# A change to a kernel

A Trainium2 kernel in raw Bass. Each change is traced through the code before it is run; then its result is given, and at the end why.

## The inputs

From the reference program:

~~~python
D_MODEL = 1024
BATCH = 1
SEQ = 1024
DEPTH = 1
D_MIX = D_MODEL
RET_HEADS = 8
RET_HEAD_DIM = 64
RET_WIDTH = RET_HEADS * RET_HEAD_DIM
RET_CHUNK = 128
ROPE_BASE = 10000.0
DSA_HEADS = 8
DSA_HEAD_DIM = 64
DSA_WIDTH = DSA_HEADS * DSA_HEAD_DIM
DSA_LATENT = 128
IDX_HEADS = 8
IDX_DIM = 64
IDX_TOPK_MAX = 256
Q_BLOCK = 128
PLE_DIM = 256
D_FF = -(-8 * D_MODEL // (3 * 256)) * 256
EPS = 1e-6
IN_COLS = 4 * RET_WIDTH + DSA_WIDTH + DSA_LATENT + IDX_HEADS * IDX_DIM + IDX_DIM + IDX_HEADS
kernel_name = "hymba_style_retention_dsa_hybrid"
_drawn_inputs = setup_inputs
def setup_inputs(seed: int = 0) -> dict:
    key = jax.random.key(seed)
    ks = jax.random.split(key, 24)
    f32 = jnp.float32
    def nrm(k, shape, fan_in):
        return jax.random.normal(k, shape, f32) * (fan_in ** -0.5)
    def gain(k, shape):
        return 1.0 + 0.02 * jax.random.normal(k, shape, f32)
    def bias(k, shape):
        return 0.02 * jax.random.normal(k, shape, f32)
    L = DEPTH
    x = jax.random.normal(ks[0], (BATCH, SEQ, D_MODEL), f32)
    p = jax.random.normal(ks[1], (DEPTH, BATCH, SEQ, PLE_DIM), f32)
    offsets = jax.random.randint(ks[2], (BATCH, 1), 0, 1024, dtype=jnp.int32)
    positions = offsets + jnp.arange(SEQ, dtype=jnp.int32)[None, :]
    return {
        "x": x,
        "p": p,
        "positions": positions,
        "pre_mix_g": gain(ks[3], (L, D_MODEL)),
        "w_in": nrm(ks[4], (L, D_MODEL, IN_COLS), D_MODEL),
        "ret_norm_g": gain(ks[5], (L, RET_HEADS, RET_HEAD_DIM)),
        "ret_norm_b": bias(ks[6], (L, RET_HEADS, RET_HEAD_DIM)),
        "kv_norm_g": gain(ks[7], (L, DSA_LATENT)),
        "idx_k_norm_g": gain(ks[8], (L, IDX_DIM)),
        "idx_k_norm_b": bias(ks[9], (L, IDX_DIM)),
        "w_uk": nrm(ks[10], (L, DSA_HEADS, DSA_HEAD_DIM, DSA_LATENT), DSA_HEAD_DIM),
        "w_uv": nrm(ks[11], (L, DSA_HEADS, DSA_LATENT, DSA_HEAD_DIM), DSA_LATENT),
        "w_out": nrm(ks[12], (L, D_MIX, D_MODEL), D_MIX),
        "post_mix_g": gain(ks[13], (L, D_MODEL)),
        "pre_ffn_g": gain(ks[14], (L, D_MODEL)),
        "w_ffn_gate": nrm(ks[15], (L, D_MODEL, D_FF), D_MODEL),
        "w_ffn_up": nrm(ks[16], (L, D_MODEL, D_FF), D_MODEL),
        "w_ffn_down": nrm(ks[17], (L, D_FF, D_MODEL), D_FF),
        "post_ffn_g": gain(ks[18], (L, D_MODEL)),
        "w_ple_up": nrm(ks[19], (L, PLE_DIM, D_MODEL), PLE_DIM),
        "w_ple_gate": nrm(ks[20], (L, D_MODEL, D_MODEL), D_MODEL),
        "ple_norm_g": gain(ks[21], (L, D_MODEL)),
    }
def setup_inputs(seed=0):
    import zlib
    import numpy as np
    out = dict(_drawn_inputs(seed))
    spreads = {}
    factors = {'ret_norm_g': 20.082,
     'ret_norm_b': 19.814,
     'kv_norm_g': 5.943,
     'idx_k_norm_g': 3.347,
     'idx_k_norm_b': 3.91,
     'post_mix_g': 3.679,
     'pre_ffn_g': 3.819,
     'post_ffn_g': 19.524,
     'ple_norm_g': 23.85}
    for name, (base, spread) in spreads.items():
        noise = np.random.default_rng([zlib.crc32(name.encode()), seed]).standard_normal(out[name].shape)
        drawn = base * np.exp(spread * noise) if base else spread * noise
        out[name] = __import__('jax').numpy.asarray(drawn.astype(out[name].dtype))
    for name, factor in factors.items():
        out[name] = (out[name] * factor).astype(out[name].dtype)
    return out
~~~

## The kernel

This version passes the check below. Parts that the changes do not touch are left out, as marked.

~~~python
from contextlib import ExitStack
import numpy as np
import concourse.bass as bass
from concourse import mybir
F32 = mybir.dt.float32
F32R = mybir.dt.float32r
I32 = mybir.dt.int32
ALU = mybir.AluOpType
ACT = mybir.ActivationFunctionType
AX = mybir.AxisListType
P = 128
S = 1024
D = 1024
RT = S // P
KT = D // P
H = 8
HD = 64
NP = H // 2
# ... lines 19 to 24 left out
SMALL = P + HD + H
RW = 640
RV, RG_ = 2 * P, 4 * P
# ... lines 28 to 31 left out
ROUNDS = TOPK // 8
UNROLL = 8
TWO_PI = 2.0 * np.pi
MAGIC = 12582912.0
PI_CAP = 3.1415925
# ... lines 37 to 49 stand in the diff
    c2 = float(np.float32(np.round(c2 * 2.0 ** 20) / 2.0 ** 20))
# ... lines 51 to 57 stand in the diff
    kb = 1024
    def sb(name, shape, at, dt=F32):
# ... lines 60 to 67 stand in the diff
    IKB = sb("ikb", [P, HD], 2.5)
    INV = sb("inv", [P, 32], 2.75)
    COS = sb("cos", [P, RT, 32], 3)
    SIN = sb("sin", [P, RT, 32], 4)
    RT2 = sb("rt2", [P, 256], 5)
# ... lines 73 to 78 stand in the diff
    for name, n in (("ss0", 8), ("v0", 8), ("rs0", 8), ("half", 16), ("ssn", 16), ("vn", 16), ("rsn", 16),
                    ("mu", 8), ("pos", 8), ("sum", 16), ("rsum", 16), ("nmax", 4), ("ssm", 8), ("vm", 8),
                    ("rsm", 8), ("ssf", 8), ("vf", 8), ("rsf", 8)):
        cols[name] = SML[:, at:at + n]
        at += n
# ... lines 84 to 92 left out
    AQ = sb("aq", [P, NP, S], 148)
# ... lines 94 to 102 left out
    NXM = sb("nxm", [P, RT, HD], 184)
    KN = sb("kn", [P, RT, P], 186)
    KH = sb("kh", [P, S], 192.5, F32R)
    KL = sb("kl", [P, S], 196.5, F32R)
    AC = sb("ac", [P, RT, SMALL], 200.5)
# ... lines 108 to 117 stand in the diff
    Y = sb("y", [P, RT, P], 12)
    RG = sb("rg", [P, 512], 16)
    RB = sb("rb", [P, 512], 18)
    YRT = [sb(f"yrt{i}", [P, S], a) for i, a in enumerate((168, 192.5, 196.5, 200.5))]
    WO = sb("wo", [P, KT, D], 76)
# ... lines 123 to 133 left out
    YDT = sb("ydt", [P, NP, P], 134)
# ... lines 135 to 137 left out
    FTH = [sb(f"fth{i}", [P, KT, 512], a, F32R) for i, a in enumerate((148, 44))]
    FTL = sb("ftl", [P, KT, S], 12, F32R)
    WR0 = [sb(f"wrf{j}", [P, KT, P], a) for j, a in enumerate((72, 108))]
    RAWS = [sb(f"raws{i}", [P, 2, KT, P], a) for i, a in enumerate((60, 164))]
# ... lines 142 to 144 left out
    GH = [sb(f"gh{i}", [P, KT, P], a, F32R) for i, a in enumerate((68, 108))]
    GL = [sb(f"gl{i}", [P, KT, P], a, F32R) for i, a in enumerate((60, 164))]
    UH = [sb(f"uh{i}", [P, 4, P], a, F32R) for i, a in enumerate((72, 136))]
    UL = [sb(f"ul{i}", [P, 4, P], a, F32R) for i, a in enumerate((66, 170))]
# ... lines 149 to 158 left out
    HBP = [sb(f"hbp{i}", [P, 2, 512], a) for i, a in enumerate((136, 108))]
    HBX = sb("hbx", [P, 4, S], 12)
    HB = [[HBX[:, 2 * j:2 * j + 2, 512:S] for j in range(2)],
# ... lines 162 to 165 left out
    RWA = [sb(f"ra{i}", [P, 512], a[0]) for i, a in enumerate(RING)]
    RWB = [sb(f"rb{i}", [P, 512], a[1]) for i, a in enumerate(RING)]
    AL = [sb(f"al{i}", [P, 512], a[0], F32R) for i, a in enumerate(RING)]
    BL = [sb(f"bl{i}", [P, 512], a[1], F32R) for i, a in enumerate(RING)]
    AH = [sb(f"ah{i}", [P, 512], a[2], F32R) for i, a in enumerate(RING)]
    BH = [sb(f"bh{i}", [P, 512], a[3], F32R) for i, a in enumerate(RING)]
    FO = sb("fo", [P, 2, RT, 512], 12)
# ... lines 173 to 182 left out
    XS = [[sb(f"xs{i}{j}", [P, 512], a) for j, a in enumerate(b)] for i, b in enumerate(((164, 166), (10, 74)))]
    X2H = [sb(f"x2h{i}", [P, KT, P], a, F32R) for i, a in enumerate((180, 196))]
    X2L = [sb(f"x2l{i}", [P, KT, P], a, F32R) for i, a in enumerate((184, 200))]
# ... lines 186 to 189 left out
    JK2 = sb("jk2", [P, 512], 204)
    JF = sb("jf", [P, D], 6)
    SMF = sb("smf", [P, 64], 206.25)
    PS = ctx.enter_context(nc.psum_tensor("ps", [P, 8 * 512], F32))
    def bank(i, n=512):
# ... lines 195 to 201 stand in the diff
        v_out load_cd load_tab load_pos load_const load_gin load_gain load_wuk load_wo
        load_retg load_pn st_x1""".split()
    s = {n: sem(n) for n in names}
    load_x = [sem(f"load_x{i}") for i in range(RT)]
    load_raw = [sem(f"load_raw{i}") for i in range(8)]
# ... lines 207 to 217 left out
    def pair(j, n=1024):
        return PS[:, 1024 * j:1024 * j + n]
# ... lines 220 to 237 left out
    def rounds_beside(t):
        b, h = divmod(t, H)
        return ROUND_HEADS[:BESIDE.get(b, 0)].count(h)
    HALF = (slice(0, HD), slice(HD, P))
    def query_cols(g):
        return slice(0, 512 - B0 * P) if g < KT + 4 else slice(512 - B0 * P, S - B0 * P)
    KEYS_AT = KT + 5
# ... lines 245 to 251 stand in the diff
    YR_STEP = {1: NP - 2, 9: NP - 1}
    def at_block(t, lag):
        b, h = divmod(t - lag, H)
        return b if h == H - 1 and 0 <= b < RT else None
    def ret_pair_due(n):
        hp, r = divmod(n - YR_LAG, RT)
        return hp - 2 if r == 0 and 2 <= hp < NP else None
    def at_half(t, lag):
        g, h = divmod(t - lag, 4)
        return g if h == 3 and 0 <= g < 2 * RT else None
    def ql_due(t):
        b, h = divmod(t + 4, H)
# ... lines 264 to 280 left out
    tp_at = {u: n for n, u in enumerate(tp_use)}
# ... lines 282 to 285 left out
    ROWS_IN_TURN = (4, 5, 6, 7, 0, 1, 2, 3)
# ... lines 287 to 346 left out
    def _(sp):
# ... lines 348 to 350 left out
        def proj_weights(n):
            c, k = divmod(n, KT)
# ... lines 353 to 360 left out
            elif c == 0:
                sp.dma_start(dst[:, 0:P], w[:, C_AC:C_AC + P]).then_inc(sm, 16)
                sp.dma_start(dst[:, P:SMALL], w[:, C_IK:C_IK + HD + H]).then_inc(sm, 16)
            elif c == 6:
                sp.dma_start(dst[:, :], w[:, C_AQ:C_AQ + 512]).then_inc(sm, 16)
            else:
                src = w[:, 0:4 * 512].rearrange("p (g c) -> p g c", g=4)[:, :, (c - 2) * P:(c - 1) * P]
                sp.dma_start(dst[:, :].rearrange("p (g c) -> p g c", g=4), src).then_inc(sm, 16)
        def store_retention(n):
            hp, r = divmod(n, RT)
            sp.wait_ge(s["p_rot"], n + 1)
            sp.dma_start(ret_dram[hp, r * P:(r + 1) * P, :], STG[n % 2][:, :]).then_inc(st_ret[n % 2], 16)
# ... lines 373 to 378 stand in the diff
        for n in range(4, KT):
            proj_weights(n)
        for r in range(2, 5):
            sp.dma_start(XN[r][:, :], x_t[:, r, :]).then_inc(load_x[r], 16)
        with nc.allow_non_contiguous_dma(reason="1024 positions, once"):
            sp.dma_start(POSI[:, :], positions[0].rearrange("(r p) -> p r", p=P)).then_inc(s["load_pos"], 16)
        sp.dma_start(INV[:, :], inv_freq).then_inc(s["load_pos"], 16)
# ... lines 386 to 390 left out
        for g in range(-4, LAST):
            if g + 12 < LAST:
                proj_weights(g + 12)
            if 0 <= g - 17 < NP * RT:
                store_retention(g - 17)
        sp.wait_ge(s["t_unit"], 6 * RT)
        for hp in range(NP):
            for i in range(2):
# ... lines 399 to 405 stand in the diff
                    sp.wait_ge(s["a_silu"], hp - 1)
                    sp.wait_ge(s["t_ro"], RT * (hp - 2) + (half + 1) * RT // 2)
                sp.dma_start(RP[hp % 2][:, rows, :], ret_dram[hp].rearrange("(r p) c -> p r c", p=P)[:, rows, :])\
                  .then_inc(load_rp[hp % 2][half], 16)
# ... lines 410 to 414 left out
        sp.wait_ge(s["p_zero"], 6)
        for h in range(H):
            j = HD * (h % 2)
            sp.dma_start(WUK[j:j + HD, h, :], w_uk[0, h]).then_inc(s["load_wuk"], 16)
            sp.dma_start(WUV[:, h, j:j + HD], w_uv[0, h]).then_inc(s["load_wuk"], 16)
        sp.wait_ge(s["v_y"], NP)
# ... lines 421 to 424 left out
        def gate_up(g):
            for j, w in enumerate((w_ffn_gate, w_ffn_up)):
                src = w[0].rearrange("(k p) f -> p k f", p=P)[:, :, tile_of(g) * P:(tile_of(g) + 1) * P]
                sp.dma_start(RAWS[g % 2][:, j, :, :], src).then_inc(load_wr[g % 2], 16)
        for b in range(RT):
            if b == RT - 2:
                sp.wait_ge(s["t_lg"], (RT - 1) * H)
                for j, w in enumerate((w_ffn_gate, w_ffn_up)):
# ... lines 433 to 438 left out
            sp.dma_start(x1_dram[b * P:(b + 1) * P, :], XR[b % 2][:, :]).then_inc(s["st_x1"], 16)
# ... lines 440 to 459 left out
        def down(n):
# ... lines 461 to 475 left out
            src = h_dram[phi + i][:, half, :] if kind == "h" else hs_dram[phi, i][:, half, :]
            sp.dma_start(RWA[n % DRING][:, :], src).then_inc(load_dr[n % DRING], 16)
            kind, i, dh = DOWN_COLS[m]
            if kind == "w":
                src = w_ffn_down[0, (phi + i) * P:(phi + i + 1) * P, dh * 512:(dh + 1) * 512]
            else:
                src = wt_dram[phi, i]
            sp.dma_start(RWB[n % DRING][:, :], src).then_inc(load_dr[n % DRING], 16)
# ... lines 484 to 498 left out
        for n in range(DRING, DSTEPS):
            down(n)
            if n == 7:
                sp.dma_start(WUR[:, :, :], w_ple_up[0].rearrange("(k p) d -> p k d", p=P)).then_inc(load_wg[0], 16)
# ... lines 503 to 505 left out
            if n in GATE_STEP:
                k = GATE_STEP.index(n)
                sp.dma_start(WGR[:, k, 1, :], w_ple_gate[0, k * P:(k + 1) * P, :]).then_inc(load_wg[k % 2], 16)
# ... lines 509 to 524 left out
    def _(pe):
# ... lines 526 to 556 left out
        def unit(g):
# ... lines 558 to 566 left out
            for k in range(KT):
# ... lines 568 to 571 left out
                if c in (1, 6):
                    m, half = u % 4, u // 4
                    cs, rs = slice(m * P, (m + 1) * P), slice(half * 512 + 512 - unit_width(g), (half + 1) * 512)
                    last = mm3(o, hi[:, k, cs], lo[:, k, cs], XTH[:, k, rs], XTL[:, k, rs], k == 0, k == KT - 1)
                else:
                    rs = slice(u * P, (u + 1) * P)
                    last = mm3(o, XTH[:, k, rs], XTL[:, k, rs], hi[:, k, 0:width(c)], lo[:, k, 0:width(c)],
# ... lines 579 to 589 left out
        def pair_bank(n):
            hp, r = divmod(n, RT)
# ... lines 592 to 595 left out
            if n >= 2:
                pe.wait_ge(s["a_rb"], n - 1)
            if ret_pair_due(n - RAHEAD - 1) is not None:
                pe.wait_ge(s["a_yrt"], ret_pair_due(n - RAHEAD - 1) + 1)
            rp, o = RP[hp % 2], bank(n % 2)
# ... lines 601 to 608 stand in the diff
            pe.wait_ge(s["a_rb"], n + 1)
            if n >= 2:
                pe.wait_ge(s["a_st"], n - 1)
            for h in range(2):
                j = slice(HD * h, HD * h + HD)
                qk = QKT[hp % 2]
                m = pe.matmul(bank(2 + 2 * (n % 2) + h, P), qk[j, r, P:2 * P], qk[j, r, 0:P],
                              start=True, stop=True)
            m.then_inc(s["t_sc"], 1)
# ... lines 618 to 633 stand in the diff
            pe.wait_ge(s["v_y"], hp + 1)
            pe.wait_ge(s["a_rb"], min((hp + 2) * RT + YR_LAG + RAHEAD + 1, NP * RT))
            for r in range(RT):
                m = pe.transpose(pair(0)[:, r * P:(r + 1) * P], Y[:, r, :], ID)
# ... lines 638 to 650 stand in the diff
            if tp_at[use] >= 1:
                pe.wait_ge(s["a_tp"], tp_at[use])
        def ms_free(use):
            a, v = ms_read(ms_at[use])
            if a:
# ... lines 656 to 658 left out
        def latent_queries(b, half):
            ms_free(("ql", b, half))
            for hh in range(4):
                h = 4 * half + hh
                m = pe.matmul(bank(7)[:, hh * P:(hh + 1) * P], WUK[:, h, :], AQ[:, h // 2, b * P:(b + 1) * P],
                              start=True, stop=True)
            m.then_inc(s["t_ms"], 1)
        def logits(t):
            b, h = divmod(t, H)
# ... lines 668 to 674 left out
            for k0 in range(0, keys, 512):
                k1 = min(k0 + 512, keys)
                m = pe.matmul(pair(t % 2)[:, k0:k1], QL[b % 2][:, h, :], CKVT[:, k0:k1], start=True, stop=True)
# ... lines 678 to 706 left out
        def pair_outputs_transposes(hp):
            pe.wait_ge(s["v_y"], hp + 1)
# ... lines 709 to 712 left out
            if hp < NP - 1:
                pe.wait_ge(s["t_tp"], tp_at[("yr", hp)] + 1)
                pe.sem_inc(s["t_yr"], 1)
        def out_projection(b, part):
# ... lines 717 to 720 left out
            for k in range(part * NP, (part + 1) * NP):
                src = YRT[k][:, b * P:(b + 1) * P] if k < NP else YDT[:, k - NP, :]
# ... lines 723 to 733 left out
        pe.wait_ge(s["a_yrt"], NP - 2)
        pe.wait_ge(s["a_rb"], NP * RT)
# ... lines 736 to 740 left out
        pe.wait_ge(s["a_o"], NP * RT)
# ... lines 742 to 856 left out
        def down(n):
# ... lines 858 to 860 left out
            for r in (0, 2, 1, 3) if n == 0 else range(4):
                if phi == 0:
                    down_bank_free(m, r)
                rs = slice(r * P, (r + 1) * P)
# ... lines 865 to 868 left out
        def x2_transposes(i):
# ... lines 870 to 874 left out
            for k in range(KT):
                src = FO[:, k // 4, ROWS_IN_TURN[i], k % 4 * P:(k % 4 + 1) * P]
# ... lines 877 to 892 left out
        def embed(i):
# ... lines 894 to 900 left out
            rs = slice(r * P, (r + 1) * P)
# ... lines 902 to 916 left out
    def _(act):
        sc = nc.scalar
        def square(r):
# ... lines 920 to 922 left out
            sc.activation(pair(3), XN[r][:, :], ACT.Square, accum_out=cols["ss0"][:, r:r + 1]).then_inc(s["a_sq"], 1)
        def x_hi(r):
            act.wait_ge(s["t_xt"], r + 1)
            sc.copy(XTH[:, :, r * P:(r + 1) * P], pair(1 + r % 2).rearrange("p (k c) -> p k c", k=KT))\
              .then_inc(s["a_xh"], 1)
        def w_hi(n):
            c, k = divmod(n, KT)
# ... lines 930 to 933 left out
            sc.copy(WBH[c % 2][:, k, 0:w], RAW[raw_slot(n)][:, 0:w]).then_inc(s["a_whi"], 1)
        def evacuate(g):
            c, u = divmod(g, KT)
            act.wait_ge(s["t_unit"], g + 1)
            o = bank(g % 2)
            m, half = u % 4, u // 4
            if c == 1:
                for h, j in enumerate(HALF):
                    ins = sc.copy(QS[j, 2 * m + h, query_cols(g)], bank(g % 2, unit_width(g))[j, :])
            elif c == 6:
                ins = sc.copy(AQ[:, m, half * 512:(half + 1) * 512], o)
            elif c == 0:
                ins = sc.copy(AC[:, u, :], o[:, 0:SMALL])
            else:
# ... lines 948 to 957 stand in the diff
                ins = sc.copy(STG[n % 2][:, RG_:RG_ + P], o[:, 3 * P:4 * P])
            ins.then_inc(s["a_ev"], 1)
        for r in range(RT + 5):
            if r < RT:
# ... lines 962 to 974 left out
        for g in range(KT, 2 * KT):
            w_hi(g + KT)
            evacuate(g)
            if g == KEYS_AT:
                act.wait_ge(s["t_nt"], 1)
                sc.copy(KH[:, :], pair(1)).then_inc(s["a_kh"], 1)
        def relu_scores(n):
            o = pair(1 + n % 2, (B0 + n // H + 1) * P)
# ... lines 983 to 986 left out
                relu_scores(n)
            if g + KT < LAST:
                w_hi(g + KT)
            evacuate(g)
# ... lines 991 to 1011 stand in the diff
            if hp >= 2:
                act.wait_ge(s["v_y"], hp - 1)
            sc.activation(SGR[hp % 2][:, :, :], RP[hp % 2][:, :, RG_:RG_ + P], ACT.Silu).then_inc(s["a_silu"], 1)
        def read_ret(hp):
            if hp == 0:
                for i in range(2):
                    act.wait_ge(st_ret[i], 16 * 4 * NP)
            act.wait_ge(s["t_yr"], hp + 1)
# ... lines 1020 to 1032 stand in the diff
                read_ret(ret_pair_due(n))
        def read_queries(b, half):
            n = ms_at[("ql", b, half)]
            act.wait_ge(s["t_ms"], n + 1)
            if b >= 2:
                act.wait_ge(s["t_lg"], H * (b - 1))
            sc.mul(QL[b % 2][:, 4 * half:4 * half + 4, :], bank(7).rearrange("p (h c) -> p h c", h=4), HD ** -0.5)\
              .then_inc(s["a_ms"], 1)
        def exponent(t):
            b, h = divmod(t, H)
# ... lines 1043 to 1050 left out
        def read_probs(t):
# ... lines 1052 to 1055 left out
            sc.copy(PT[t % 2][:, 0:keys], pair(2, keys)).then_inc(s["a_tp"], 1)
        def read_latent(g):
# ... lines 1058 to 1060 left out
            sc.copy(OTS[g % 2][:, :], bank(6)).then_inc(s["a_ots"], 1)
        def read_y(b):
# ... lines 1063 to 1065 left out
            sc.copy(YDT[:, :, :], bank(7).rearrange("p (k c) -> p k c", k=NP)).then_inc(s["a_ms"], 1)
        def read_mix(b):
# ... lines 1068 to 1070 left out
            sc.copy(MXS[:, :], pair(2)).then_inc(s["a_tp"], 1)
# ... lines 1072 to 1081 left out
        def read_ffn_rows(b):
            act.wait_ge(s["t_tp"], tp_at[("ft", b)] + 1)
            sc.copy(FTR[:, :, b * P:(b + 1) * P], pair(2).rearrange("p (k c) -> p k c", k=KT)).then_inc(s["a_tp"], 1)
        def rows_hi(half, k):
            sc.copy(FTH[half][:, k, :], FTR[:, k, half * 512:(half + 1) * 512]).then_inc(s["a_fth"], 1)
        def second_gate_hi():
# ... lines 1088 to 1090 left out
            sc.copy(WH[1][:, :, :, :], RAWS[1][:, :, :, :]).then_inc(s["a_gh"], 1)
        def sum_rows_hi(i):
# ... lines 1093 to 1099 left out
            sc.copy(TH[i][:, :, :], TS[i][:, :, :]).then_inc(s["a_fth"], 1)
        def weights_hi(g, part):
            slot = g % 2
            if part == 0:
# ... lines 1104 to 1111 left out
                sc.copy(GH[slot][:, :, :], RAWS[slot][:, 0, :, :]).then_inc(s["a_gh"], 1)
            elif part == 1:
# ... lines 1114 to 1118 left out
                sc.copy(SSH[slot][:, :, :, :], SS[slot][:, :, :, :]).then_inc(s["a_gh"], 1)
            else:
# ... lines 1121 to 1127 left out
                sc.copy(UH[slot][:, :, :], RAWS[slot][:, 1, 4:KT, :]).then_inc(s["a_gh"], 1)
        def silu_gate(f, half):
# ... lines 1130 to 1133 left out
            sc.activation(SG[half][:, :], bank(4 * f + 2 * half), ACT.Silu).then_inc(s["a_sg"], 1)
        def first_term(g):
# ... lines 1136 to 1138 left out
            sc.copy(S1B[:, :], bank(g % 2)).then_inc(s["a_sg"], 1)
        def silu_first(g):
            act.wait_ge(s["t_gu"], gu_at(g, 2))
            act.wait_ge(s["v_ht"], ev_at[("h1", g - 1)] if g > G0 else 4)
            sc.activation(SG[0][:, :], bank(g % 2), ACT.Silu).then_inc(s["a_sg"], 1)
# ... lines 1144 to 1152 left out
        sc.copy(CKVT[:, :], pair(0)).then_inc(s["a_nt"], 1)
        read_queries(0, 0)
        read_queries(0, 1)
        for t in range(STEPS + TAIL):
# ... lines 1157 to 1170 left out
            if t in YR_STEP:
                act.wait_ge(s["t_tp"], tp_at[("yr", YR_STEP[t])] + 1)
                sc.copy(YRT[YR_STEP[t]][:, :], pair(2)).then_inc(s["a_tp"], 1)
# ... lines 1174 to 1204 left out
        def down_hi(n):
# ... lines 1206 to 1214 left out
            sc.copy(AH[i][:, :], RWA[i][:, :]).then_inc(s["a_dhh"], 1)
            sc.copy(BH[i][:, :], RWB[i][:, :]).then_inc(s["a_dhh"], 1)
        def store_hidden(g):
            phi, j = divmod(g, 2)
            act.wait_ge(s["v_ht"], ev_at[("hidden", g, 1) if g < 2 else ("h2", g)])
            src = HBP[j][:, :, :] if phi == 0 else HB[phi % 2][j]
            act.dma_start(h_dram[tile_of(g)], src).then_inc(st_h[phi % 2], 16)
# ... lines 1222 to 1252 left out
        def square_into(use, src, col):
# ... lines 1254 to 1256 left out
            sc.activation(junk[:, :], src, ACT.Square, accum_out=SMF[:, col:col + 1]).then_inc(s["a_sqs"], 1)
# ... lines 1258 to 1267 left out
        def read_product(m, r):
# ... lines 1269 to 1271 left out
            sc.copy(FO[:, 0, 4 + r if m == 1 else r, :], bank(r)).then_inc(s["a_fo"], 1)
        def x2_hi(i):
# ... lines 1274 to 1278 left out
            sc.copy(X2H[i % 2][:, :, :], pair(2 + i % 2).rearrange("p (k c) -> p k c", k=KT)).then_inc(s["a_x2h"], 1)
        for n in range(4, DSTEPS):
# ... lines 1281 to 1285 left out
            if n == 10:
                act.wait_ge(load_wg[0], 16)
                sc.copy(WUH[:, :, :], WUR[:, :, :]).then_inc(s["a_wgh"], 1)
            if n in (14, 15):
                act.wait_ge(s["load_pn"], 16)
                act.wait_ge(s["move_wt"], wt_stored(FH - 2))
                sc.copy(PTH[:, n - 14, :], PTR[:, n - 14, :]).then_inc(s["a_pth"], 1)
# ... lines 1293 to 1301 left out
            if n - 3 in GATE_STEP:
                k = GATE_STEP.index(n - 3)
                act.wait_ge(load_wg[k % 2], 16 * (k // 2 + 2 - k % 2))
                sc.copy(WG[:, k, 0, :], WGR[:, k, 1, :]).then_inc(s["a_wgh"], 1)
# ... lines 1306 to 1309 left out
        for i in range(RT):
# ... lines 1311 to 1315 left out
            sc.activation(SGG[:, :], pair(0), ACT.Sigmoid).then_inc(s["a_sig"], 1)
# ... lines 1317 to 1321 left out
    def _(dve):
        v = nc.vector
        made = [0]
        def link(ins):
            made[0] += 1
            ins.then_inc(s["v_link"], 1)
            dve.wait_ge(s["v_link"], made[0])
# ... lines 1329 to 1334 left out
        def x_lo(r):
            dve.wait_ge(s["a_xh"], r + 1)
            rs = slice(r * P, (r + 1) * P)
            v.tensor_tensor(XTL[:, :, rs], pair(1 + r % 2).rearrange("p (k c) -> p k c", k=KT),
                            XTH[:, :, rs].bitcast(F32), ALU.subtract).then_inc(s["v_xl"], 1)
        def query_lo(g):
            dve.wait_ge(s["a_ev"], g + 1)
            for h, (j, i) in enumerate(zip(HALF, HALF[::-1])):
                q = QS[:, 2 * (g % 4) + h, query_cols(g)]
                ins = v.tensor_tensor(q[i, :], bank(g % 2, unit_width(g))[j, :], q[j, :].bitcast(F32), ALU.subtract)
# ... lines 1345 to 1348 left out
            link(v.tensor_copy(cols["pos"], POSI[:, :]))
            inv_b = INV[:, :].unsqueeze(1).to_broadcast([P, RT, 32])
            link(v.tensor_tensor(ANG[:, :, :], cols["pos"].unsqueeze(2).to_broadcast([P, RT, 32]), inv_b, ALU.mult))
# ... lines 1352 to 1378 left out
        def key_norms(step):
# ... lines 1380 to 1400 left out
            elif step == 4:
                v.tensor_tensor(KN[:, :, 0:HD], NXM[:, :, :], rows(IKB, HD), ALU.add)
                v.tensor_tensor(KN[:, :, HD:P], NXM[:, :, :], rows(IKB, HD), ALU.add).then_inc(s["v_kn"], 1)
# ... lines 1404 to 1406 left out
            elif step == 6:
                dve.wait_ge(s["a_kh"], 1)
                v.tensor_tensor(KL[:, :], pair(1), KH[:, :].bitcast(F32), ALU.subtract).then_inc(s["v_kl"], 1)
# ... lines 1410 to 1412 left out
        def add_head(n):
# ... lines 1414 to 1416 left out
            if h:
                dve.wait_ge(s["v_acc"], n)
                ins = v.scalar_tensor_tensor(sc_b, o, WI[:, b, h:h + 1], sc_b, ALU.mult, ALU.add)
# ... lines 1420 to 1454 left out
        def ret_center(hp):
# ... lines 1456 to 1459 left out
            dve.wait_ge(s["a_o"], RT * (hp + 1))
# ... lines 1461 to 1465 left out
            v.tensor_scalar(cols["vn"], cols["ssn"], 1.0 / HD, EPS, ALU.mult, ALU.add).then_inc(s["v_lnv"], 1)
        def ret_scale(hp, step):
            o = O[hp % 2][:, :, :]
            gain = (RG, RB)[step == 2][:, hp * P:(hp + 1) * P].unsqueeze(1).to_broadcast([P, RT, P])
            if step == 0:
                dve.wait_ge(s["p_lnr"], hp + 1)
# ... lines 1472 to 1475 left out
            else:
                dve.wait_ge(s["a_silu"], hp + 1)
                if hp >= 1:
                    dve.wait_ge(s["t_yr"], hp)
                v.tensor_tensor(Y[:, :, :], o, SGR[hp % 2][:, :, :], ALU.mult).then_inc(s["v_y"], 1)
# ... lines 1481 to 1486 left out
        for hp in range(NP - 1):
# ... lines 1488 to 1526 left out
        def add_mix(b):
            dve.wait_ge(load_xr[b % 2], 16 * (b // 2 + 1))
            v.tensor_tensor(XR[b % 2][:, :], XR[b % 2][:, :], MXS[:, :], ALU.add).then_inc(s["v_x1"], 1)
# ... lines 1530 to 1535 left out
        def rows_lo(half, k):
            rs = slice(half * 512, (half + 1) * 512)
# ... lines 1538 to 1546 left out
        def first_gate_lo():
            dve.wait_ge(s["a_gh"], 1)
            for j in range(2):
                ins = v.tensor_tensor(WL[0][:, j, :, :], WR0[j][:, :, :], WH[0][:, j, :, :].bitcast(F32), ALU.subtract)
# ... lines 1551 to 1560 left out
        def sum_row(i, part):
            if i == 1 and part < 2:
# ... lines 1563 to 1569 left out
                ins = v.tensor_tensor(TS[1][:, :, cs], second_rows(K0, cs), FTH[0][:, K0, cs].bitcast(F32), ALU.subtract)
            elif i == 1:
                dve.wait_ge(s["v_ts"], 3)
                ins = v.tensor_tensor(TS[1][:, :, :], TS[1][:, :, :], FTL[:, K0, 0:512].bitcast(F32), ALU.subtract)
            elif i == 3:
                cs = (EARLY_COLS, LATE_COLS)[part]
                ins = v.tensor_tensor(TS[3][:, :, cs], second_rows(K1, cs), second_rows(K0, cs), ALU.subtract)
            elif i == 2:
                dve.wait_ge(s["v_ts"], 4)
                ins = v.tensor_tensor(TS[2][:, :, :], second_rows(K1, slice(0, 512)), TS[1][:, :, :], ALU.subtract)
            elif part == 0:
                dve.wait_ge(s["v_ts"], 6)
                ins = v.tensor_tensor(TS[4][:, :, :], FTH[0][:, K1, :].bitcast(F32), TS[2][:, :, :], ALU.subtract)
            else:
                dve.wait_ge(s["v_ts"], 7)
                ins = v.tensor_tensor(TS[4][:, :, :], TS[4][:, :, :], FTL[:, K1, 0:512].bitcast(F32), ALU.add)
# ... lines 1586 to 1591 left out
        def weight_sums(g):
# ... lines 1593 to 1601 left out
            v.tensor_tensor(ss[:, 0, :, :], a21, a22, ALU.add).then_inc(s["v_ws"], 1)
# ... lines 1603 to 1617 left out
        def row_half(name, g):
# ... lines 1619 to 1621 left out
            if name == "u2":
# ... lines 1623 to 1626 left out
                ins = v.tensor_tensor(u2, c, s1, ALU.add)
            elif name == "u3":
# ... lines 1629 to 1634 left out
                ins = v.tensor_tensor(U3B[:, :], c, s1, ALU.add)
            elif name == "c22":
# ... lines 1637 to 1639 left out
                ins = v.tensor_tensor(hb2, b, U3B[:, :], ALU.add)
            elif name == "c21":
                dve.wait_ge(s["t_gu"], gu_at(g, 4))
                ins = v.tensor_tensor(hb1, c, s1, ALU.add)
            elif name == "h1":
                after("c21", g)
                dve.wait_ge(s["a_sg"], sg_at[("sg1", g)])
                ins = v.tensor_tensor(hb1, hb1, SG[0][:, :], ALU.mult)
            elif name == "c12":
                dve.wait_ge(s["t_gu"], gu_at(g, 3))
                after("u2", g)
                ins = v.tensor_tensor(u2, b, u2, ALU.add)
            else:
                dve.wait_ge(s["a_sg"], sg_at[("sg2", g)])
                after("c22", g)
                ins = v.tensor_tensor(hb2, hb2, u2, ALU.mult)
# ... lines 1656 to 1712 left out
        def row_sums(phi):
# ... lines 1714 to 1719 left out
            v.tensor_tensor(o[1][:, 1, :], a[0][:, 1, :], a[1][:, 1, :], ALU.add).then_inc(s["v_hs"], 1)
# ... lines 1721 to 1768 left out
        def read_sum(m, r):
# ... lines 1770 to 1785 left out
            v.tensor_tensor(dst, o, other, ALU.add).then_inc(s["v_fo"], 1)
# ... lines 1787 to 1792 left out
        def make_x2(i):
# ... lines 1794 to 1798 left out
            for dh in range(2):
# ... lines 1800 to 1802 left out
                ins = v.tensor_tensor(half, half, XS[i % 2][dh][:, :], ALU.add)
# ... lines 1804 to 1842 left out
        for i in range(RT):
# ... lines 1844 to 1849 left out
            v.tensor_tensor(UU[i % 2][:, :], pair(1), SGG[:, :], ALU.mult).then_inc(s["v_u"], 1)
# ... lines 1851 to 1865 left out
    def _(pool):
        g_ = nc.gpsimd
        made = [0]
        def link(ins):
            made[0] += 1
            ins.then_inc(s["p_link"], 1)
            pool.wait_ge(s["p_link"], made[0])
# ... lines 1873 to 1891 left out
        g_.affine_select(out=TRI[:, P:2 * P], in_=TRI[:, P:2 * P], compare_op=ALU.is_ge, fill=MASKED, base=0,
                         pattern=[[-1, P]], channel_multiplier=1).then_inc(s["p_tri"], 1)
# ... lines 1894 to 1899 left out
        for i in range(2):
            g_.memset(STG[i][:, RV:RG_], 0.0).then_inc(s["p_zero"], 1)
        def causal(b):
            pool.wait_ge(s["v_acc"], H * (b - B0 + 1))
            diag = SC[b - B0][:, b * P:(b + 1) * P]
            g_.affine_select(out=diag, in_=diag, compare_op=ALU.is_ge, fill=NONCAUSAL, base=0,
                             pattern=[[-1, P]], channel_multiplier=1).then_inc(s["p_caus"], 1)
        def rotate(n):
            r = n % RT
            st = STG[n % 2]
# ... lines 1910 to 1914 left out
            x8 = st[:, 0:256].rearrange("p (g c) -> p g c", c=32)
            x4, a4, b4 = (a.rearrange("p (g a c) -> p g a c", a=2, c=32) for a in (st[:, 0:256], RT1[:, :], RT2[:, :]))
            cos8 = COS[:, r, :].unsqueeze(1).to_broadcast([P, 8, 32])
            sin4 = SIN[:, r, :].unsqueeze(1).to_broadcast([P, 4, 32])
            g_.tensor_tensor(RT1[:, :].rearrange("p (g c) -> p g c", c=32), x8, cos8, ALU.mult)
            g_.tensor_tensor(b4[:, :, 0, :], x4[:, :, 1, :], sin4, ALU.mult)
            link(g_.tensor_tensor(b4[:, :, 1, :], x4[:, :, 0, :], sin4, ALU.mult))
            g_.tensor_tensor(x4[:, :, 0, :], a4[:, :, 0, :], b4[:, :, 0, :], ALU.subtract)
            g_.tensor_tensor(x4[:, :, 1, :], a4[:, :, 1, :], b4[:, :, 1, :], ALU.add).then_inc(s["p_rot"], 1)
        for g in range(2 * KT, LAST):
            if g + KT < LAST:
                w_lo(g + KT)
            if g < 6 * KT:
                rotate(g - 2 * KT)
# ... lines 1929 to 1961 stand in the diff
                rsqrt(cols["rsn"], cols["vn"]).then_inc(s["p_lnr"], 1)
            if n == (NP - 1) * RT + 1:
                pool.wait_ge(s["t_ro"], (NP - 1) * RT)
                g_.memset(WUK[:, :, :], 0.0).then_inc(s["p_zero"], 1)
                g_.memset(WUV[:, :, :], 0.0).then_inc(s["p_zero"], 1)
        pool.wait_ge(s["v_lnv"], NP)
        rsqrt(cols["rsn"], cols["vn"]).then_inc(s["p_lnr"], 1)
# ... lines 1969 to 1986 left out
_INS = ["x", "p", "positions", "pre_mix_g", "w_in", "ret_norm_g", "ret_norm_b", "kv_norm_g", "idx_k_norm_g",
        "idx_k_norm_b", "w_uk", "w_uv", "w_out", "post_mix_g", "pre_ffn_g", "w_ffn_gate", "w_ffn_up",
        "w_ffn_down", "post_ffn_g", "w_ple_up", "w_ple_gate", "ple_norm_g"]
def kernel(**inputs):
    import concourse.bacc as bacc
# ... lines 1992 to 1999 stand in the diff
        arrays[f"in_{name}"] = a
        args.append(nc.dram_tensor(f"in_{name}", a.shape, mybir.dt.from_np(a.dtype), kind="ExternalInput").ap())
    args.append(nc.dram_tensor("out_0", (1, S, D), F32, kind="ExternalOutput").ap())
    args.append(nc.dram_tensor("x1_rows", (S, D), F32, kind="Internal").ap())
    args.append(nc.dram_tensor("ret_rows", (NP, S, RW), F32, kind="Internal").ap())
# ... lines 2005 to 2010 left out
~~~

## The check

Each version is built for the chip and then run in the instruction-level simulator with its race detector on. The run must end, and the outputs must be finite and agree with the reference within bounds. A version can fail by a data race, a semaphore race, a deadlock, NaN or inf, wrong values, a read of memory that it has not written, or a refusal by the build. The simulator fills memory that was never written with NaN and refuses most reads of bytes that still belong to an earlier tile.

## Change 1, to the kernel above

~~~diff
--- before.py
+++ after.py
@@ -37,13 +37,9 @@
 def shape_tables():
     inv_freq = (1.0 / (10000.0 ** (np.arange(0, HD, 2, dtype=np.float64) / HD))).astype(np.float32)
     g = 1.0 - 2.0 ** (-5.0 - np.arange(H, dtype=np.float64))
-    i = np.arange(P, dtype=np.float64)[:, None]
-    q_scale = g[None, :] ** (i + 1.0)
-    k_scale = g[None, :] ** (-(i + 1.0)) * HD ** -0.5
-    small = np.concatenate([q_scale, k_scale, np.eye(P)], axis=1).astype(np.float32)
-    same_head = np.kron(np.eye(2), np.ones((HD, HD)))
-    chunk_decay = same_head[:, None, :] * np.repeat((g ** P).reshape(NP, 2), HD, axis=1)[None]
-    return np.tile(inv_freq, (P, 1)), small, chunk_decay.astype(np.float32)
+    pos = np.arange(P, dtype=np.float64)[:, None, None] + 1.0 + P * (np.arange(RT) - RT // 2)[None, :, None]
+    scales = np.concatenate([g ** pos, g ** -pos * HD ** -0.5], axis=2).astype(np.float32)
+    return np.tile(inv_freq, (P, 1)), np.eye(P, dtype=np.float32), scales
 def cody_waite():
     c1 = 6.28125
     c2 = float(np.float32(TWO_PI - c1))
@@ -51,7 +47,7 @@
     return c1, c2, float(np.float32(TWO_PI - c1 - c2))
 def build(nc, x, p, positions, pre_mix_g, w_in, ret_norm_g, ret_norm_b, kv_norm_g, idx_k_norm_g,
           idx_k_norm_b, w_uk, w_uv, w_out, post_mix_g, pre_ffn_g, w_ffn_gate, w_ffn_up, w_ffn_down,
-          post_ffn_g, w_ple_up, w_ple_gate, ple_norm_g, inv_freq, small_tab, decay_tab, out, x1_dram, ret_dram,
+          post_ffn_g, w_ple_up, w_ple_gate, ple_norm_g, inv_freq, small_tab, scale_tab, out, x1_dram, ret_dram,
           h_dram, hs_dram, wt_dram):
     ctx = ExitStack()
     base = 16512
@@ -60,8 +56,8 @@
         return nc.alloc_sbuf_tensor_at(name, shape, dt, offset=base + int(at * kb))
     def sem(name):
         return nc.alloc_semaphore(name)
-    TAB = sb("tab", [P, 2 * H + P], 0)
-    QSC, KSC, ID = TAB[:, 0:H], TAB[:, H:2 * H], TAB[:, 2 * H:]
+    TAB = sb("tab", [P, P], 0)
+    ID = TAB[:, :]
     SML = sb("sml", [P, 256], 0.75)
     KVG = sb("kvg", [P, P], 1.75)
     IKG = sb("ikg", [P, HD], 2.25)
@@ -73,6 +69,7 @@
     TRI = sb("tri", [P, 2 * P], 6)
     WI = sb("wi", [P, RT, H], 7)
     M8 = sb("m8", [P, 8], 7.25)
+    SCL = sb("scl", [P, RT, 2 * H], 7.5)
     POSI = sb("posi", [P, RT], 7.3125, I32)
     cols = {}
     at = 0
@@ -108,10 +105,9 @@
     STG = [sb(f"stg{i}", [P, RW], 200.5 + 2.5 * i) for i in range(2)]
     RT1 = sb("rt1", [P, 256], 205.5)
     RP = [sb(f"rp{i}", [P, RT, RW], 108 + 20 * i) for i in range(2)]
-    QKT = [sb("qkt0", [P, RT, 384], 60), sb("qkt1", [P, RT, 384], 24)]
-    ST = [sb(f"st{i}", [P, 256], 36 + i) for i in range(2)]
+    QKT = [sb("qkt0", [P, RT, 256], 60), sb("qkt1", [P, RT, 256], 24)]
+    ST = [sb(f"st{i}", [P, 256], 36 + i) for i in range(3)]
     RST = [sb("rst0", [P, RT, P], 72), sb("rst1", [P, RT, P], 54)]
-    CD = sb("cd", [P, NP, P], 38)
     O = [sb(f"o{i}", [P, RT, P], 42 + 4 * i) for i in range(2)]
     SGR = [sb("sgr0", [P, RT, P], 50), sb("sgr1", [P, RT, P], 172)]
     PT1 = sb("pt1", [P, RT, P], 20)
@@ -195,7 +191,7 @@
         return PS[:, 512 * i:512 * i + n]
     names = """a_sq v_var p_rs v_xn t_xt a_xh v_xl v_ang a_trig a_whi v_qlo a_kh v_kl p_wlo t_unit a_ev
         v_link p_link v_nrm p_nrs v_kn v_ac t_nt a_nt t_ix a_rl v_acc p_caus v_mask p_tri p_rot
-        t_rb a_rb p_rst t_sc a_st p_st t_ro a_o a_silu p_zero v_lnv p_lnr v_y t_yr a_yrt
+        t_rb a_rb t_sc a_st p_st t_ro a_o a_silu p_zero v_lnv p_lnr v_y t_yr a_yrt
         t_lg v_lm a_ex t_tp a_tp t_pv a_ots t_ms a_ms v_ms a_mss v_mv p_mr v_x1 a_fss v_fv p_fr v_fn
         a_fth v_ftl v_ts v_tl v_ws v_hs v_wt move_wt a_gh v_gl t_gu a_sg v_ht a_dhh v_dhl t_dn a_fo v_fo
         a_wgh v_wgl a_pth v_ptl a_sqs v_wv p_wr v_x2 t_x2 a_x2h v_x2l t_gt t_em a_sig v_u v_uv p_ur
@@ -245,7 +241,7 @@
     LAST = NCH * KT
     YR_LAG = 3
     RAHEAD = 3
-    SAHEAD = 2
+    RO_LAG = 2
     STEPS = RT * H
     ADD_LAG, SQ_LAG, FV_LAG, FN_LAG, FT_LAG = 7, 8, 9, 10, 11
     TAIL = FT_LAG + 1
@@ -373,6 +369,7 @@
         sp.dma_start(XN[0][:, :], x_t[:, 0, :]).then_inc(load_x[0], 16)
         row_gain(GIN, pre_mix_g, "load_gin")
         sp.dma_start(TAB[:, :], small_tab).then_inc(s["load_tab"], 16)
+        sp.dma_start(SCL[:, :, :], scale_tab).then_inc(s["load_cd"], 16)
         for n in range(4):
             proj_weights(n)
         sp.dma_start(XN[1][:, :], x_t[:, 1, :]).then_inc(load_x[1], 16)
@@ -399,7 +396,6 @@
                 sp.wait_ge(st_ret[i], 16 * 4 * (hp + 1))
             if hp == 1:
                 sp.wait_ge(s["t_unit"], LAST)
-                sp.dma_start(CD[:, :, :], decay_tab).then_inc(s["load_cd"], 16)
             for half in range(2):
                 rows = slice(half * RT // 2, (half + 1) * RT // 2)
                 if hp >= 2:
@@ -601,8 +597,10 @@
             pe.transpose(o[:, 0:P], rp[:, r, 0:P], ID)
             m = pe.transpose(o[:, P:2 * P], rp[:, r, P:2 * P], ID)
             if r < RT - 1:
+                if n >= 1:
+                    pe.wait_ge(s["a_rb"], n)
                 v01 = rp[:, r, RV:RV + 384].rearrange("p (h c) -> p h c", h=2)[:, :, 0:HD]
-                m = pe.matmul(o[:, 2 * P:3 * P], rp[:, r, P:2 * P], v01, start=True, stop=True)
+                m = pe.matmul(bank(7, P), rp[:, r, P:2 * P], v01, start=(r == 0), stop=True, skip_group_check=(r > 0))
             m.then_inc(s["t_rb"], 1)
         def scores(n):
             hp, r = divmod(n, RT)
@@ -618,16 +616,14 @@
         def ret_out(n):
             hp, r = divmod(n, RT)
             pe.wait_ge(s["p_st"], n + 1)
-            if r > 0:
-                pe.wait_ge(s["p_rst"], hp * (RT - 1) + r)
-            else:
+            if n == 0:
                 pe.wait_ge(s["p_zero"], 4)
-            if n >= 2:
-                pe.wait_ge(s["a_o"], n - 1)
-            o = bank(6 + n % 2, P)
+            if n >= 1:
+                pe.wait_ge(s["a_o"], n)
+            o = bank(6, P)
             pe.matmul(o, QKT[hp % 2][:, r, 0:P], RST[hp % 2][:, r, :], start=True, stop=False)
             for h in range(2):
-                m = pe.matmul(o, ST[n % 2][:, h * P:(h + 1) * P], RP[hp % 2][:, r, RV + h * P:RV + (h + 1) * P],
+                m = pe.matmul(o, ST[n % 3][:, h * P:(h + 1) * P], RP[hp % 2][:, r, RV + h * P:RV + (h + 1) * P],
                               start=False, stop=(h == 1))
             m.then_inc(s["t_ro"], 1)
         def ret_transpose(hp):
@@ -638,13 +634,13 @@
             m.then_inc(s["t_yr"], 1)
         for n in range(RAHEAD):
             pair_bank(n)
-        for n in range(NP * RT + 1):
+        for n in range(NP * RT + RO_LAG):
             if n + RAHEAD < NP * RT:
                 pair_bank(n + RAHEAD)
             if n < NP * RT:
                 scores(n)
-            if n >= 1:
-                ret_out(n - 1)
+            if n >= RO_LAG:
+                ret_out(n - RO_LAG)
             if ret_pair_due(n) is not None:
                 ret_transpose(ret_pair_due(n))
         def tp_free(use):
@@ -948,10 +944,12 @@
                 n, hp = g - 2 * KT, c - 2
                 if n == 0:
                     act.wait_ge(s["p_zero"], 2)
+                    act.wait_ge(s["load_cd"], 16)
                 if n >= 2:
                     act.wait_ge(st_ret[n % 2], 16 * (n // 2))
                 for j in range(4):
-                    col = (QSC if j < 2 else KSC)[:, 2 * hp + j % 2:2 * hp + j % 2 + 1]
+                    c0 = H * (j // 2) + 2 * hp + j % 2
+                    col = SCL[:, n % RT, c0:c0 + 1]
                     sc.activation(STG[n % 2][:, j * HD:(j + 1) * HD], o[:, j * HD:(j + 1) * HD], ACT.Copy, scale=col)
                 v01 = STG[n % 2][:, RV:RV + 384].rearrange("p (h c) -> p h c", h=2)[:, :, 0:HD]
                 sc.copy(v01, o[:, 2 * P:3 * P].rearrange("p (h c) -> p h c", h=2))
@@ -991,21 +989,28 @@
         def read_pair_bank(n):
             hp, r = divmod(n, RT)
             act.wait_ge(s["t_rb"], n + 1)
-            w = 3 * P if r < RT - 1 else 2 * P
-            sc.copy(QKT[hp % 2][:, r, 0:w], bank(n % 2, w)).then_inc(s["a_rb"], 1)
+            if r == 0 and hp < 2:
+                act.wait_ge(s["p_zero"], 3 + hp)
+            if r == 0 and hp >= 2:
+                act.wait_ge(s["t_ro"], RT * (hp - 1))
+            ins = sc.copy(QKT[hp % 2][:, r, :], bank(n % 2, 2 * P))
+            if r < RT - 1:
+                for h, j in enumerate(HALF):
+                    ins = sc.copy(RST[hp % 2][j, r + 1, j], bank(7, P)[j, j])
+            ins.then_inc(s["a_rb"], 1)
         def read_scores(n):
             act.wait_ge(s["t_sc"], n + 1)
-            if n >= 2:
-                act.wait_ge(s["t_ro"], n - 1)
+            if n >= 3:
+                act.wait_ge(s["t_ro"], n - 2)
             b0 = 1024 * (1 + n % 2)
             src = PS[:, b0:b0 + 1024].rearrange("p (h i) -> p h i", h=2)[:, :, 0:P]
-            sc.copy(ST[n % 2][:, :].rearrange("p (h i) -> p h i", h=2), src).then_inc(s["a_st"], 1)
+            sc.copy(ST[n % 3][:, :].rearrange("p (h i) -> p h i", h=2), src).then_inc(s["a_st"], 1)
         def read_out(n):
             hp, r = divmod(n, RT)
             if r == 0 and hp >= 2:
                 act.wait_ge(s["v_y"], hp - 1)
             act.wait_ge(s["t_ro"], n + 1)
-            sc.copy(O[hp % 2][:, r, :], bank(6 + n % 2, P)).then_inc(s["a_o"], 1)
+            sc.copy(O[hp % 2][:, r, :], bank(6, P)).then_inc(s["a_o"], 1)
         def ret_gate(hp):
             for half in range(2):
                 act.wait_ge(load_rp[hp % 2][half], 16 * (hp // 2 + 1))
@@ -1020,13 +1025,13 @@
             sc.copy(YRT[hp][:, :], pair(0)).then_inc(s["a_yrt"], 1)
         for n in range(RAHEAD):
             read_pair_bank(n)
-        for n in range(NP * RT + 1):
+        for n in range(NP * RT + RO_LAG):
             if n + RAHEAD < NP * RT:
                 read_pair_bank(n + RAHEAD)
             if n < NP * RT:
                 read_scores(n)
-            if n >= 1:
-                read_out(n - 1)
+            if n >= RO_LAG:
+                read_out(n - RO_LAG)
             if n % RT == 2:
                 ret_gate(n // RT)
             if ret_pair_due(n) is not None:
@@ -1929,33 +1934,16 @@
             for n in items(g):
                 if n % H == H - 1:
                     causal(B0 + n // H)
-        def next_state(n):
-            hp, r = divmod(n, RT)
-            pool.wait_ge(s["a_rb"], n + 1)
-            if r == 0 and hp >= 2:
-                pool.wait_ge(s["t_ro"], RT * (hp - 1))
-            kv, rs = QKT[hp % 2][:, r, 2 * P:3 * P], RST[hp % 2]
-            link(g_.tensor_tensor(rs[:, r + 1, :], rs[:, r, :], kv, ALU.add))
-            ins = g_.tensor_tensor(rs[:, r + 1, :], rs[:, r + 1, :], CD[:, hp, :], ALU.mult)
-            ins.then_inc(s["p_rst"], 1)
-            pool.wait_ge(s["p_rst"], hp * (RT - 1) + r + 1)
         def causal_scores(n):
             pool.wait_ge(s["a_st"], n + 1)
-            st = ST[n % 2][:, :].rearrange("p (h i) -> p h i", h=2)
+            st = ST[n % 3][:, :].rearrange("p (h i) -> p h i", h=2)
             g_.affine_select(out=st, in_=st, compare_op=ALU.is_ge, fill=0.0, base=0,
                              pattern=[[0, 2], [1, P]], channel_multiplier=-1).then_inc(s["p_st"], 1)
         pool.wait_ge(s["t_unit"], LAST)
         for i in range(2):
             g_.memset(RST[i][:, :, :], 0.0).then_inc(s["p_zero"], 1)
-        pool.wait_ge(s["p_zero"], 4)
-        pool.wait_ge(s["load_cd"], 16)
-        for n in range(SAHEAD):
-            next_state(n)
         for n in range(NP * RT):
             hp, r = divmod(n, RT)
-            m = n + SAHEAD
-            if m < NP * RT and m % RT < RT - 1:
-                next_state(m)
             causal_scores(n)
             if r == RT - 2 and hp >= 1:
                 pool.wait_ge(s["v_lnv"], hp)
@@ -1992,8 +1980,8 @@
     from concourse.bass_utils import run_bass_kernel_spmd
     nc = bacc.Bacc("TRN2", target_bir_lowering=False, num_devices=1)
     arrays, args = {}, []
-    inv_freq, small, decay = shape_tables()
-    for name, a in [(n, inputs[n]) for n in _INS] + [("inv_freq", inv_freq), ("small_tab", small), ("decay_tab", decay)]:
+    inv_freq, small, scales = shape_tables()
+    for name, a in [(n, inputs[n]) for n in _INS] + [("inv_freq", inv_freq), ("small_tab", small), ("scale_tab", scales)]:
         if name == "p":
             a = np.swapaxes(a, 2, 3)
         a = np.ascontiguousarray(a)
~~~

### Trace

1. The diff, hunk by hunk.
- `shape_tables`: per-chunk scales and `chunk_decay` give way to `scales` [P, RT, 16], with exponent `pos` centred on the sequence.
- `build`: `decay_tab` becomes `scale_tab`. `TAB` shrinks to the identity. New `SCL` at 7.5 KiB.
- `QKT` goes from 384 to 256 columns, `ST` from 2 to 3 slots, `CD` and `p_rst` go, `RO_LAG = 2` comes.
- SP: `SCL` is loaded on `load_cd`; the `CD` load goes.
- PE `pair_bank`: the kv matmul accumulates in `bank(7, P)` after a wait on `a_rb`.
- PE `ret_out`: bank 6 only, `ST[n % 3]`, no `p_rst` wait, lag 2.
- ACT `evacuate` takes its scale from `SCL`. `read_pair_bank` copies bank 7 into `RST` with new waits. `read_scores` and `read_out` follow the new slots and bank.
- Pool: `next_state` and its waits go.

2. Arithmetic. `pos` = i + 1 + 128(r − 4) runs from −511 to 512. The smallest g is 1 − 1/32, and 0.96875^−512 = e^16.3 ≈ 1.1e7, inside fp32. q·k carries g^(pos_q − pos_k)/8, the true decay, so the state is a plain sum of kᵀv over earlier chunks. `c0 = H * (j // 2) + 2 * hp + j % 2` picks columns 0..7 for q and 8..15 for k, matching the concatenation. Above the diagonal a score is at most e^4 larger, finite, and `causal_scores` fills it with 0.

3. Space. `SCL` is 8·16·4 = 512 bytes, 7.5 to 8.0 KiB; `POSI` ends at 7.34. `ST[2]` covers 38 to 39 KiB, where `CD` lay (38 to 40). Its first write, `read_scores(2)`, follows ACT's `read_pair_bank(0)`, which waits for `p_zero >= 3`, counted after Pool's `wait_ge(s["t_unit"], LAST)`. That is the gate the `CD` load had. The tensors declared from 8 KiB on are left out. `load_cd` still gets one DMA of 16, and ACT waits for it at n == 0 before the first `SCL` read.

4. Bank 7. `pair_bank(n)` waits `a_rb >= n`, so `read_pair_bank(n-1)` has finished its copies before the kv matmul adds. ACT reads only after `t_rb >= n + 1`, counted on that matmul. At n = 8, `start=True` follows `a_rb >= 8`. At n = 7 no matmul is issued and no copy is made. Do other matmuls clear bank 7's bits? `ret_out` now uses bank 6, scores use banks 2 to 5, the transposes banks 0 and 1. The Trainium skill, "PSUM — Partial Sum Buffer", states that `first_mm` clears only the bank holding the output, that `last_mm` has no effect, and that a synchronised read in mid-group is allowed. Chunks 1 to 6 therefore add onto chunk 0. The later `latent_queries` in bank 7 stands behind `pe.wait_ge(s["a_rb"], NP * RT)`.

5. `RST` contents. `RST[j, r + 1, j]` takes the diagonal head blocks; the off-diagonal blocks and row 0 keep the zeros of the memset. `p_zero` counts 1, 2 for `STG`, then 3 for `RST[0]` and 4 for `RST[1]`, which agrees with `3 + hp`. `ret_out(n)` reads row r, written in `read_pair_bank(n-1)`; PE has already passed `a_rb >= n + 1` in `scores(n)`. Overwrite for hp = 2: `t_ro >= 8` means `ret_out(7)` is done, the last reader of `RST[0]` and `QKT[0]` for hp = 0. Both orders are covered.

6. Does that new `t_ro` wait close a cycle? `read_pair_bank(16)` stands in ACT trip 13, and `ret_out(7)` in PE trip 9. `ret_out(7)` needs `p_st >= 8` and `a_o >= 7` (ACT trip 8), both earlier. For hp = 3, trip 21 needs `ret_out(15)` from trip 17. No cycle.

7. Bank 6 and `ST`. `ret_out(n)` waits `a_o >= n`, so `read_out(n-1)` has emptied bank 6. `read_scores(n)` writes slot n % 3 after `t_ro >= n - 2`, that is `ret_out(n-3)`, which itself waited `p_st >= n - 2`; both earlier users of the slot are done. In PE trip n, `pair_bank(n+3)` needs ACT trip n−1, `scores(n)` earlier trips, `ret_out(n-2)` needs `read_out(n-3)` from ACT trip n−1. ACT trip n needs PE trip n. The loop runs to n = 33, giving `ret_out(31)` and `read_out(31)`.

8. Does the extra lag meet `ret_gate`? It runs at n % 8 == 2, now with range 34: n = 2, 10, 18, 26; n = 34 is not reached. `ret_gate(2)` at ACT trip 18 waits for `load_rp`, whose DMAs need `t_ro >= 4` and `8`, and for `v_y >= 1`. `v_y` 1 needs `a_o >= 8` (ACT trip 9), `a_silu >= 1`, and `p_lnr >= 1`, which Pool gives at n = 14 after `causal_scores(14)`. All precede trip 18. `read_out(16)` with its `v_y >= 1` wait also sits in trip 18.

9. `RP` reload against PE. `pair_bank(16)` in trip 13 needs half 0 (`t_ro >= 4`, trip 5); `pair_bank(20)` in trip 17 needs `t_ro >= 8` (trip 9). For hp = 3, `a_silu >= 2` comes at ACT trip 10 and `t_ro >= 12, 16` at PE trips 13 and 17, before trips 21 and 25. The load waits in `pair_bank` themselves are left out.

10. Pool's `rsqrt` at n = 14, 22, 30 waits `v_lnv >= hp`, which needs `a_o >= 8 hp`, from ACT trips 9, 17, 25. `ret_transpose` falls at n = 19 and 27: `v_y >= 1` and `2`, `a_rb >= 23` and `31`, given in ACT trips 19 and 27 after `pair_bank(22)` and `(30)` of the same PE trip. `v_y` 2 needs `p_lnr` 2 (Pool n = 22) and `t_yr >= 1` (trip 19). The `WUK` memset at n = 25 waits `t_ro >= 24`, `ret_out(23)` in PE trip 25, which needs only `p_st >= 24` and `a_o >= 23`. The margin has shrunk by one trip but holds. The DVE loop order is left out.

11. Waits removed with `next_state`: `a_rb`, `t_ro`, `p_rst`, `p_zero >= 4`, `load_cd`, and the `p_link` wait of its `link`. Each guarded `RST` or `CD` and reappears on ACT or PE. Pool's next instruction after the memsets touches `ST`, not `RST`. Is `QKT` row 1 onward guarded for hp ≥ 2? It follows the r == 0 wait on the same ACT sequencer. The new copies are fp32, PSUM to SBUF, starting at partition 0 or 64 on both sides; they write bytes disjoint from the `QKT` copy, and `a_rb` rides on the last one. That the last copy's completion covers the earlier ones rests on ScalarE's strict FIFO queue, which the same PSUM page states.

12. Weighing. No step reached a fault. The riskiest new access is the matmul accumulating into bank 7 beside ACT's copies out of it, closed by `pe.wait_ge(s["a_rb"], n)` and `act.wait_ge(s["t_rb"], n + 1)`. The remaining doubt lies in the handling of `skip_group_check` and in the left-out layout and DVE loop. The forecast is a pass.

Verdict before the run: it passes the check (chance of passing: 80 in 100).

### Result

The version passed the check. It also gave the right result on a Trainium2 chip.

## Why change 1 passed

A near version failed with a data race:

~~~text
PsumBankConflict: PSUM bank conflict (core 0): PE WRITE(ps) and the earlier Activation READ(ps) both use PSUM bank 2, partitions 0-31, and nothing orders them: the earlier instruction is Activation instruction #360 and engine PE is only synchronized with Activation instructions through #359.
Prior Instruction I-9116 : ACT TensorCopy wait:S[t_sc]>=1 out=[dt.float32@st0_112_set:[[256, 128], [1, 256]]] in=[dt.float32@ps_set+1024:[[4096, 128], [512, 2], [1, 128]]]  update:S[a_st]++1
[cut]
~~~

From that version to this one:

~~~diff
--- before.py
+++ after.py
@@ -601,5 +601,5 @@
                     pe.wait_ge(s["a_rb"], n)
                 v01 = rp[:, r, RV:RV + 384].rearrange("p (h c) -> p h c", h=2)[:, :, 0:HD]
-                m = pe.matmul(bank(4, P), rp[:, r, P:2 * P], v01, start=(r == 0), stop=True, skip_group_check=(r > 0))
+                m = pe.matmul(bank(7, P), rp[:, r, P:2 * P], v01, start=(r == 0), stop=True, skip_group_check=(r > 0))
             m.then_inc(s["t_rb"], 1)
         def scores(n):
@@ -611,5 +611,5 @@
                 j = slice(HD * h, HD * h + HD)
                 qk = QKT[hp % 2]
-                m = pe.matmul(bank(2 + h)[:, n % 2 * P:(n % 2 + 1) * P], qk[j, r, P:2 * P], qk[j, r, 0:P],
+                m = pe.matmul(bank(2 + 2 * (n % 2) + h, P), qk[j, r, P:2 * P], qk[j, r, 0:P],
                               start=True, stop=True)
             m.then_inc(s["t_sc"], 1)
@@ -619,7 +619,7 @@
             if n == 0:
                 pe.wait_ge(s["p_zero"], 4)
-            if n >= 2:
-                pe.wait_ge(s["a_o"], n - 1)
-            o = bank(6 + n % 2, P)
+            if n >= 1:
+                pe.wait_ge(s["a_o"], n)
+            o = bank(6, P)
             pe.matmul(o, QKT[hp % 2][:, r, 0:P], RST[hp % 2][:, r, :], start=True, stop=False)
             for h in range(2):
@@ -997,5 +997,5 @@
             if r < RT - 1:
                 for h, j in enumerate(HALF):
-                    ins = sc.copy(RST[hp % 2][j, r + 1, j], bank(4, P)[j, j])
+                    ins = sc.copy(RST[hp % 2][j, r + 1, j], bank(7, P)[j, j])
             ins.then_inc(s["a_rb"], 1)
         def read_scores(n):
@@ -1003,5 +1003,6 @@
             if n >= 3:
                 act.wait_ge(s["t_ro"], n - 2)
-            src = pair(1).rearrange("p (h i) -> p h i", h=2)[:, :, n % 2 * P:(n % 2 + 1) * P]
+            b0 = 1024 * (1 + n % 2)
+            src = PS[:, b0:b0 + 1024].rearrange("p (h i) -> p h i", h=2)[:, :, 0:P]
             sc.copy(ST[n % 3][:, :].rearrange("p (h i) -> p h i", h=2), src).then_inc(s["a_st"], 1)
         def read_out(n):
@@ -1010,5 +1011,5 @@
                 act.wait_ge(s["v_y"], hp - 1)
             act.wait_ge(s["t_ro"], n + 1)
-            sc.copy(O[hp % 2][:, r, :], bank(6 + n % 2, P)).then_inc(s["a_o"], 1)
+            sc.copy(O[hp % 2][:, r, :], bank(6, P)).then_inc(s["a_o"], 1)
         def ret_gate(hp):
             for half in range(2):
~~~

The running state takes a PSUM bank for a whole head pair, and all eight banks were already in use. This version frees bank 7 by folding the output ping-pong into `bank(6, P)` and tightening the wait to `pe.wait_ge(s["a_o"], n)`, so no matmul overlaps the previous read. The scores keep `bank(2 + 2 * (n % 2) + h, P)`: banks 2 and 3 for even n, 4 and 5 for odd n. The wait `pe.wait_ge(s["a_st"], n - 1)` covers `read_scores(n-2)`, the last reader of the same banks.

The near version freed bank 4 instead and packed both parities into column halves, `bank(2 + h)[:, n % 2 * P:(n % 2 + 1) * P]`, under the same wait. The message names the ACT copy waiting on `t_sc>=1`, which is `read_scores(0)`, reading bank 2. The PE instruction is cut from the message. The next matmul into bank 2 is in `scores(1)`, which has no `a_st` wait since n < 2. For later n the wait covers `read_scores(n-2)` but not `read_scores(n-1)`, which reads the same banks. The deciding rule is in the Trainium skill, "PSUM — Partial Sum Buffer", and the message agrees: two engines on one bank and quadrant collide even at disjoint columns, so the guard goes by bank. Bank 7 obeys it through `pe.wait_ge(s["a_rb"], n)` and `act.wait_ge(s["t_rb"], n + 1)`.

The trace in hindsight. One sentence of step 11 is false: not every removed wait guarded `RST` or `CD`, and not every one reappears. Pool's `a_rb` wait guarded its read of the kv columns `QKT[hp % 2][:, r, 2 * P:3 * P]`, which are gone. `p_rst` is deleted, and the `a_rb` wait in `scores(n)` now orders the `RST` read in `ret_out(n)`, as step 5 says. The verdict is not affected. Steps 4 and 7 decided it: bank 7 is closed by `a_rb >= n` and `t_rb >= n + 1`, bank 6 by `a_o >= n`. Step 4 named banks 2 to 5 for the scores but did not test them against the `a_st` wait, the place where the near version broke; those lines are unchanged in this change. Steps 3, 9 and 10 rested on left-out lines: the layout from 8 KiB on, the load waits in `pair_bank`, the DVE loop order. The result settles these and the doubt over `skip_group_check`.

To carry over. When a change frees a PSUM bank by merging a ping-pong pair into one bank, check that the writer's wait moves from the reader two trips back to the reader one trip back. Disjoint columns of the same bank and quadrant do not count as separate slots.
